# A change to a kernel

A Trainium2 kernel in raw Bass. Each change is traced through the code before it is run; then its result is given, and at the end why.

## The inputs

From the reference program:

~~~python
D_MODEL = 1024
BATCH = 1
SEQ = 512
DEPTH = 1
HEAD_DIM = 64
NSA_HEADS = 8
NSA_KV_HEADS = 2
SWA_HEADS = 8
SWA_KV_HEADS = 2
N_HEADS = NSA_HEADS + SWA_HEADS
MIX_WIDTH = N_HEADS * HEAD_DIM
CMP_LEN = 32
CMP_STRIDE = 16
CMP_HIDDEN = 128
SEL_LEN = 64
N_SEL = 16
NSA_WINDOW = 512
NSA_Q_BLOCK = 64
SWA_WINDOW = 128
SWA_Q_BLOCK = 128
D_FF = 2816
CONV_W = 3
PLE_DIM = 256
RMS_EPS = 1e-6
NEG_INF = -1e30
FORCE_BONUS = 1e6
NSA_Q_W = NSA_HEADS * HEAD_DIM
NSA_KV_W = NSA_KV_HEADS * HEAD_DIM
NSA_GATE_W = 3 * NSA_HEADS
SWA_Q_W = SWA_HEADS * HEAD_DIM
SWA_KV_W = SWA_KV_HEADS * HEAD_DIM
IN_SPLITS = [NSA_Q_W] + [NSA_KV_W] * 6 + [NSA_GATE_W, SWA_Q_W, SWA_KV_W, SWA_KV_W]
IN_WIDTH = sum(IN_SPLITS)
IN_SPLIT_POINTS = [int(v) for v in np.cumsum(IN_SPLITS)[:-1]]
GRID_W = 64
NA_HEADS = 8
NA_HEAD_DIM = 64
NA_WIDTH = NA_HEADS * NA_HEAD_DIM
NA_ROWS = 8
NA_COLS = 16
RET_HEADS = 4
RET_QK_DIM = 64
RET_V_DIM = 2 * RET_QK_DIM
RET_QK_WIDTH = RET_HEADS * RET_QK_DIM
def setup_inputs(seed=0):
    out = dict(first_inputs(seed))
    for name, value in second_inputs(seed + 1).items():
        if name != "x":
            out[name + "_2"] = value
    return out
def setup_inputs(seed=0):
    import zlib
    import numpy as np
    out = dict(_drawn_inputs(seed))
    spreads = {}
    factors = {'cmp_pe_k': 8.0,
     'cmp_pe_v': 4.998,
     'attn_post_g': 3.182,
     'mlp_pre_g': 3.063,
     'conv_b': 8.0,
     'mlp_post_g': 4.633,
     'na_rpb_2': 200.0,
     'ret_norm_gain_2': 22.544,
     'norm_mix_2': 5.492,
     'norm_mlp_2': 14.252,
     'norm_final_2': 19.153}
    for name, (base, spread) in spreads.items():
        noise = np.random.default_rng([zlib.crc32(name.encode()), seed]).standard_normal(out[name].shape)
        drawn = base * np.exp(spread * noise) if base else spread * noise
        out[name] = __import__('jax').numpy.asarray(drawn.astype(out[name].dtype))
    for name, factor in factors.items():
        out[name] = (out[name] * factor).astype(out[name].dtype)
    return out
~~~

## The kernel

This version passes the check below. Parts that the changes do not touch are left out, as marked.

~~~python
from contextlib import ExitStack
import numpy as np
import concourse.bass as bass
from concourse import mybir
F32 = mybir.dt.float32
F32R = mybir.dt.float32r
ALU = mybir.AluOpType
ACT = mybir.ActivationFunctionType
AX = mybir.AxisListType
P = 128
T = 512
EPS = 1e-6
# ... lines 13 to 23 left out
def plan():
    out = []
    def add(name, n, cols, at=0):
        out.extend((name, at + i, cols) for i in range(n))
# ... lines 28 to 32 left out
    add("w_swa", 4, 512, 2)
    for step in sorted(FILL1):
# ... lines 35 to 48 stand in the diff
    add("w_naq", 2, 512)
# ... lines 50 to 62 left out
WHERE = {(name, k): i for i, (name, k, _) in enumerate(PIECES)}
# ... lines 64 to 68 left out
    def up(self, *keys, by=1):
        self.n += by
        for k in keys:
            self.value[k] = self.n
        return self.h, by
    def at(self, key):
        return self, self.value.get(key, 0) if Sig.counting else self.value[key]
# ... lines 76 to 79 left out
    def wait_ge(self, *marks):
        for sig, v in marks:
            if self.seen.get(sig, 0) < v:
                self.seen[sig] = v
                self.op.wait_ge(sig.h, v)
class Count:
    def then_inc(self, handle, by):
        return self
    def wait_ge(self, handle, v):
        return self
    def matmul(self, *a, **k):
        return self
    def transpose(self, *a, **k):
        return self
    def activation(self, *a, **k):
        return self
    def tensor_tensor(self, *a, **k):
        return self
    def tensor_scalar(self, *a, **k):
        return self
    def scalar_tensor_tensor(self, *a, **k):
        return self
# ... lines 102 to 115 left out
        self.aps, self.free, self.had, self.of, self.out = aps, list(range(8)), {}, {}, {}
    def again(self):
        self.free, self.had = list(range(8)), {}
    def take(self, key):
        b = self.free.pop(0)
        before = self.had.get(b)
        self.had[b], self.of[key] = key, b
        return self.aps[b], [s.at(k) for s, k in self.out.get(before, ())]
    def give(self, key):
        self.free.append(self.of[key])
    def ap(self, key):
        return self.aps[self.of.get(key, 0)]
    def read(self, key, *by):
        self.out[key] = by
# ... lines 130 to 147 left out
        for kb, col in grp:
# ... lines 149 to 155 left out
        self.keys = list(keys)
    def ap(self, key):
        return self.aps[self.place[key] % len(self.aps)]
    def read(self, key, *by):
        self.out[key] = by
    def before(self, key):
        i = self.place[key] - len(self.aps)
        return [s.at(k) for s, k in self.out.get(self.keys[i], ())] if i >= 0 else []
def build(nc, ins, out):
    ctx = ExitStack()
    with ctx:
        top = [nc.sbuf_base + (-nc.sbuf_base) % 64]
        def at(name, cols, dt, addr):
            return nc.alloc_sbuf_tensor_at(name, [P, cols], dt, offset=addr)
# ... lines 170 to 181 left out
        bank = Banks([ctx.enter_context(nc.psum_tensor(f"bank{i}", [P, 512], F32)) for i in range(8)])
        RAW = [new(f"raw{i}", 512) for i in range(NRAW)]
        W = [Pair(new(f"wh{i}", 512, F32R), new(f"wl{i}", 512, F32R)) for i in range(NW)]
        r_bc, r2_bc = new("r_bc", T), new("r2_bc", T)
# ... lines 186 to 188 left out
        ones = new("ones", P)
# ... lines 190 to 196 left out
        AH, AL = at("AH", 4096, F32R, aA), at("AL", 4096, F32R, aA + 16384)
        BH, BL = at("BH", 4096, F32R, aB), at("BL", 4096, F32R, aB + 16384)
        A = [Pair(AH[:, T * i:T * (i + 1)], AL[:, T * i:T * (i + 1)]) for i in range(8)]
# ... lines 200 to 202 left out
        base = top[0]
# ... lines 204 to 225 left out
        X = new("X", 4096)
        ACC = new("ACC", 4096)
        PH, PL = new("PH", 1024, F32R), new("PL", 1024, F32R)
        a_big = [new(f"big{i}", T + 2) for i in range(6)]
        praw = new("praw", 1024)
        Pc = [Pair(PH[:, T * i:T * (i + 1)], PL[:, T * i:T * (i + 1)]) for i in range(2)]
# ... lines 232 to 234 left out
        SILU = [at(f"silu{i}", T, F32, a_v2 + 2048 * i) for i in range(2)]
# ... lines 236 to 244 left out
        aR = region(6144)
        dpn, w896 = at("dpn", 896, F32, aR + 12288), at("w896", 896, F32, aR + 15872)
        RQ, RK, NQ, NK, T1 = [], [], [], [], []
        for j in range(2):
            o = aR + 12288 * j
            RQ.append(Pair(at(f"rqa{j}", T, F32R, o), at(f"rqb{j}", T, F32R, o + 2048)))
            RK.append(Pair(at(f"rka{j}", T, F32R, o + 4096), at(f"rkb{j}", T, F32R, o + 6144)))
            for g in range(2):
# ... lines 253 to 258 stand in the diff
        def cols(n):
# ... lines 260 to 279 left out
        g_pre, g_post, g_mpre, g_mpost, g2mix, g2mlp, g2fin = (cc(8) for _ in range(7))
# ... lines 281 to 286 left out
        def chunk(t, c):
            return t[:, T * c:T * (c + 1)]
# ... lines 289 to 301 stand in the diff
        tk += [("vc", b) for b in range(4)]
        tk += [("sw", 0), ("rot", 0), ("sw", 1), ("rot", 1), ("sw", 2), ("rot", 2), ("sw", 3), ("rot", 3)]
        tk += [("gate", 0), ("gate", 1), ("hd", 0), ("hd", 1), ("naq", 0), ("gate", 2), ("gate", 3), ("hd", 2), ("hd", 3)]
        tk += [("naq", i) for i in range(1, 8)] + [("x4", "v"), ("x4", "r")]
        tk += [(k, c) for c in range(32) for k in ("rl", "rs")] + [("x5", "d")]
        tmp = Ring(a_tmp, tk)
        big = Ring(a_big, ff)
# ... lines 309 to 311 left out
        s_mm = sem("s_mm")
        s_sc = sem("s_sc")
        s_tr = sem("s_tr")
        s_pv = sem("s_pv")
        s_st = sem("s_st")
        s_cm = sem("s_cm")
        s_wh = sem("s_wh")
        s_xh = sem("s_xh")
        s_qh = sem("s_qh")
        s_th = sem("s_th")
        s_sq = sem("s_sq")
        s_ex = sem("s_ex")
        s_fn = sem("s_fn")
        s_cp = sem("s_cp")
        s_wl = sem("s_wl")
        s_xl = sem("s_xl")
# ... lines 328 to 331 left out
        s_sv = sem("s_sv")
        s_rs = sem("s_rs")
        s_ad = sem("s_ad")
        s_dv = sem("s_dv")
        s_wlg = sem("s_wlg")
        s_xlg = sem("s_xlg")
        s_adg = sem("s_adg")
        s_gp = sem("s_gp")
        s_z = sem("s_z")
# ... lines 341 to 343 left out
        s_x2 = [sem(f"s_xr{c}") for c in range(4)]
        s_p = sem("s_p")
# ... lines 346 to 395 left out
        def tensor(e):
            t = e.op
            def weights(name, k):
                i = WHERE[name, k]
                e.wait_ge(low(i))
                return W[i % NW], i
            def triple(o, w, xh, xl, wl, start, stop, skip=False):
# ... lines 403 to 409 stand in the diff
                    e.wait_ge(*free)
# ... lines 411 to 418 stand in the diff
                        e.wait_ge(ready(ks[s + j]))
                        for g in range(G):
                            c = (j * G + g) * P
                            m = triple(bs[g][:, :], w.h[:, c:c + P], x.h, x.l, w.l[:, c:c + P], s + j == 0, s + j == n - 1)
                            done = [("o", keys[g])] if s + j == n - 1 else []
# ... lines 424 to 439 left out
            def tokens(name, src, ready, N, mids):
                bs = []
# ... lines 442 to 445 left out
                for k in range(8):
# ... lines 447 to 451 left out
                    for b in range(4):
# ... lines 453 to 456 left out
                        done = [("o", (name, b))] if k == 7 else []
# ... lines 458 to 461 left out
            def sums(key, src, *ready):
                b, free = bank.take(("st", key))
                e.wait_ge(*free, *ready)
                t.matmul(b[:, :], ones[:, :], src, start=True, stop=True).then_inc(*s_st.up(key))
                bank.give(("st", key))
            def columns(key, ready):
                b, free = bank.take(("col", key))
                e.wait_ge(*free, ready, s_tab.at("tab"))
                for i in range(4):
# ... lines 471 to 482 stand in the diff
                e.wait_ge(*free, s_rs.at((key, "diag")))
                t.matmul(b[:, :], ones[:, :], tmp.ap((key, "d"))[:, 0:T], start=True, stop=True).then_inc(*s_st.up(("bk", key)))
                bank.give(("bk", key))
            e.wait_ge(s_z.at("ones"))
# ... lines 487 to 633 left out
            for i in range(2):
                keys = [("wo", 4 * i + g) for g in range(4)]
# ... lines 636 to 651 stand in the diff
                def act_ready(k, c0=c0):
                    return s_xlg.at(("ff", c0 + k))
                for i in range(2):
                    keys = [("dn", gi, 4 * i + g) for g in range(4)]
                    product("w_dn1", 16 * gi + n * i, B, act_ready, range(n), 4, 1, keys)
# ... lines 657 to 681 stand in the diff
                                          })
            for b in range(4):
                bank.give(("w_vret", b))
            def s_part(p, jb):
                bs = []
# ... lines 687 to 719 left out
            def spread(h):
                b, free = bank.take(("hb", h))
                e.wait_ge(*free, s_rs.at(("hd", h)))
                t.matmul(b[:, :], ones[:, :], tmp.ap(("hd", h))[:, 0:T], start=True, stop=True).then_inc(*s_st.up(("hb", h)))
                bank.give(("hb", h))
# ... lines 725 to 817 left out
            for i in range(2):
                keys = [("xo", 4 * i + g) for g in range(4)]
# ... lines 820 to 822 left out
            def x4(k):
                return s_xl.at(("x4", k))
            for gi in range(4):
# ... lines 826 to 832 stand in the diff
                    return s_xlg.at(("up", 8 * gi + k))
                for i in range(2):
                    keys = [("xd", gi, 4 * i + g) for g in range(4)]
# ... lines 836 to 842 stand in the diff
            made = [0]
            def hi(upto):
                while made[0] <= min(upto, N_PIECES - 1):
                    i = made[0]
                    made[0] += 1
                    n = PIECES[i][2]
                    e.wait_ge(s_raw[i % NRAW].at(i))
                    if i >= NW:
                        e.wait_ge(s_mm.at(("p", i - NW)))
                    a.activation(W[i % NW].h[:, 0:n], RAW[i % NRAW][:, 0:n], ACT.Copy).then_inc(*s_wh.up(i))
            def ahead(name, k, n):
                for i in range(n - 1):
                    hi(WHERE[name, k + i] + 4)
# ... lines 856 to 868 stand in the diff
                k = key if key[0] == "hn" else key[0]
                e.wait_ge(s_st.at(k), *tmp.before(kr), s_z.at("ones"))
                a.activation(r0[:, 0:T], b[:, :], ACT.Ln, bias=eps, scale=1.0 / 128 if key[0] == "hn" else 1.0 / 1024).then_inc(*s_fn.up((k, "ln")))
                e.wait_ge(s_fn.at((k, "ln")))
                a.activation(r0[:, 0:T], r0[:, 0:T], ACT.Exp, scale=-0.5).then_inc(*s_fn.up((k, "r0")))
# ... lines 874 to 882 stand in the diff
                    a.activation(dst.h, src, ACT.Copy).then_inc(*s_xh.up((key, c)))
                else:
                    a.activation(dst.h, src, ACT.Copy, scale=scale).then_inc(*s_xh.up((key, c)))
# ... lines 886 to 993 left out
            for s in range(34):
# ... lines 995 to 1021 left out
                if 1 <= s <= 32:
                    u = s - 1
                    kind, j, g = unit(u)
                    if kind == "cmp":
                        e.wait_ge(s_tr.at((u, 0)), *([s_pv.at(u - 3)] if u > 8 else [s_adg.at(("n0", 7))]))
                        a.activation(pct.h[:, :], bank.ap(("tr", u, 0))[:, :], ACT.Copy).then_inc(*s_th.up((u, 0)))
                    else:
                        v = unit_before(u)
                        turned(SWA if kind == "swa" else NSA, u, PT[buf_of(u)], [s_pv.at(v)] if v >= 0 else [])
# ... lines 1031 to 1045 stand in the diff
            def conv_mid(k):
                e.wait_ge(s_sv.at(("a", k)), *tmp.before(("y", k)))
                a.activation(tmp.ap(("y", k))[:, 0:T], big.ap(k)[:, 2:T + 2], ACT.Identity, bias=conv[:, 4 * k + 3:4 * k + 4],
                             scale=conv[:, 4 * k + 2:4 * k + 3]).then_inc(*s_fn.up(("conv", k)))
# ... lines 1050 to 1058 left out
            def ff_step(c, j, c0, free):
# ... lines 1060 to 1094 left out
            def decay_exp(h):
                e.wait_ge(s_dv.at(("decay", h)))
                a.activation(GD[h][:, :], GD[h][:, :], ACT.Exp).then_inc(*s_fn.up(("decay", h)))
            c0, g0 = 0, 0
            for gi, n in enumerate(FF1):
                free = piece("w_dn1", 16 * (gi - 1) + 2 * FF1[gi - 1] - 1) if gi else piece("w_o_nsa", 7)
# ... lines 1101 to 1114 stand in the diff
                for i in range(2):
                    for j in range(n):
# ... lines 1117 to 1121 left out
                        if gi == 0 and i == 1:
                            if j == 3:
                                log_decays()
                            elif j > 3:
                                decay_exp(j - 4)
# ... lines 1127 to 1155 stand in the diff
            for b in range(4):
                e.wait_ge(s_rs.at(("col", "x3")), s_dv.at(("vc", b)), piece("w_pg", 15))
                a.activation(A[b].h, tmp.ap(("vc", b))[:, 0:T], ACT.Copy, scale=rcol[:, b:b + 1]).then_inc(*s_xh.up(("vr", b)))
# ... lines 1159 to 1175 left out
            def gate(h):
                t, sg = tmp.ap(("gate", h)), SILU[h % 2]
# ... lines 1178 to 1313 left out
            for gi in range(4):
                for i in range(2):
                    k0 = 16 * gi + 8 * i
# ... lines 1317 to 1332 left out
                for i in range(2):
                    k0 = 16 * gi + 8 * i
                    ahead("w_dn2", k0, 8)
                    if gi == 3:
                        for g in range(4):
                            c = 4 * i + g
                            square("x5", c, chunk(X, c), s_sv.at(("xd", 3, c)))
                            e.wait_ge(s_sq.at(("x5", c)))
# ... lines 1341 to 1346 stand in the diff
            def lo(upto):
                while made[0] <= min(upto, N_PIECES - 1):
                    i = made[0]
                    made[0] += 1
                    if i in ON_POOL:
                        continue
                    n, w = PIECES[i][2], W[i % NW]
                    e.wait_ge(s_wh.at(i))
                    v.tensor_tensor(w.l[:, 0:n], RAW[i % NRAW][:, 0:n], w.h[:, 0:n], ALU.subtract).then_inc(*s_wl.up(i))
            def ahead(name, k, n):
                for i in range(n - 1):
                    lo(WHERE[name, k + i] + 4)
            def behind(name, k):
                lo(WHERE[name, k] + 4)
            def split(key, c, dst, src, scale):
                e.wait_ge(s_xh.at((key, c)))
                if scale is None:
                    v.tensor_tensor(dst.l, src, dst.h, ALU.subtract).then_inc(*s_xl.up((key, c)))
                else:
                    v.scalar_tensor_tensor(out=dst.l, in0=src, scalar=scale, in1=dst.h, op0=ALU.mult,
                                           op1=ALU.subtract).then_inc(*s_xl.up((key, c)))
            def newton(key, kv, kr, scale, dst, *free):
# ... lines 1369 to 1385 left out
                v.tensor_copy(rcol, b[:, :].rearrange("p (b q) -> p b q", q=P)[:, :, 0]).then_inc(*s_rs.up(("col", key)))
                bank.read(("col", key), (s_rs, ("col", key)))
            def soon(key):
# ... lines 1389 to 1403 left out
                e.wait_ge(s_rs.at((key, 4)), *tmp.before((key, "d")), s_tab.at("tab"))
                for i in range(4):
                    m = v.tensor_scalar(d[:, P * i:P * i + P], ident[:, :], rv_out[:, i:i + 1], None, ALU.mult)
# ... lines 1407 to 1413 stand in the diff
            def scaled(key, ready, col=None, const=None):
                b, t = bank.ap(key), tmp.ap(key)
                e.wait_ge(s_mm.at(("o", key)), *tmp.before(key), ready)
# ... lines 1417 to 1600 left out
                later = FILL1.get(s, ())
# ... lines 1602 to 1607 stand in the diff
                    e.wait_ge(s_mm.at(("o", key)), s_cp.at(("wos", 7)), s_pv.at(31))
                    v.tensor_tensor(chunk(ACC, c), bank.ap(key)[:, :], chunk(acc1, c), ALU.add).then_inc(*s_sv.up(("y1", c)))
# ... lines 1610 to 1625 stand in the diff
                    x1_sum(c + 1)
                split("x1", c, A[c], chunk(X, c), g_mpre[:, c:c + 1])
# ... lines 1628 to 1638 stand in the diff
                y = tmp.ap(("y", k))
                e.wait_ge(s_fn.at(("conv", k)), s_sv.at(("a", k)))
# ... lines 1641 to 1652 left out
            def ff_step(c, j):
# ... lines 1654 to 1701 left out
            def log_decays():
                e.wait_ge(s_fn.at("lg"))
                v.tensor_scalar(lg[:, 4:8], lg[:, 4:8], -1.0, None, ALU.mult).then_inc(*s_dv.up("lg"))
            c0, g0 = 0, 0
            for gi, n in enumerate(FF1):
                for c in range(c0, c0 + n, 2):
                    for j in range(8):
                        lo(WHERE["w_gu", g0 + j] + 4)
                        if c == c0:
                            if gi and j < 4:
# ... lines 1712 to 1720 stand in the diff
                for i in range(2):
# ... lines 1722 to 1730 left out
                            decay(j - 4)
# ... lines 1732 to 1777 stand in the diff
            lo(WHERE["w_vret", 5] + 4)
            e.wait_ge(s_rs.at("x3"), s_t2.at("in"))
# ... lines 1780 to 2010 left out
            for gi in range(4):
                for i in range(2):
                    k0 = 16 * gi + 8 * i
# ... lines 2014 to 2023 left out
                        v.scalar_tensor_tensor(out=r[:, 0:T], in0=bank.ap(("up", k))[:, :], scalar=0.0, in1=r_bc[:, :], op0=ALU.max,
                                               op1=ALU.mult).then_inc(*s_sv.up(("up", k)))
                        bank.read(("up", k), (s_sv, ("up", k)))
                    behind("w_up", k0 + 7)
                for i in range(2):
                    k0 = 16 * gi + 8 * i
                    ahead("w_dn2", k0, 8)
                    for g in range(4):
                        c = 4 * i + g
                        x_add(c, ("xd", gi, c), ("xd", gi, c), s_sv.at(("xo", c) if gi == 0 else ("xd", gi - 1, c)), s_sq.at(("x4", c)),
                              s_xl.at(("x4", c)))
                        if gi == 3:
                            add_square("x5", c, r2_bc)
# ... lines 2037 to 2044 stand in the diff
            def lo(upto):
                while made and made[0] <= upto:
                    i = made.pop(0)
                    n, w = PIECES[i][2], W[i % NW]
                    e.wait_ge(s_wh.at(i))
                    g.tensor_tensor(w.l[:, 0:n], RAW[i % NRAW][:, 0:n], w.h[:, 0:n], ALU.subtract).then_inc(*s_wlg.up(i))
            def add_square(key, c, dst):
                if c:
                    e.wait_ge(s_sq.at((key, c)), s_sq.at((key, 0)), *([s_adg.at((key, c - 1))] if c > 1 else []))
                    g.tensor_tensor(dst[:, :], dst[:, :], sqr.ap((key, c))[:, 0:T], ALU.add).then_inc(*s_adg.up((key, c)))
                    sqr.read((key, c), (s_adg, (key, c)))
# ... lines 2056 to 2066 left out
            for s in range(34):
                for name, i in FILL1.get(s, ()):
                    lo(WHERE[name, i] + 4)
            e.wait_ge(s_pv.at(31))
# ... lines 2071 to 2085 stand in the diff
                    x = B[k - c0]
# ... lines 2087 to 2097 stand in the diff
                w = tmp.ap(("sw", r))
                e.wait_ge(s_cp.at(("sw", r)), s_dv.at("tables"))
                g.tensor_tensor(w[:, 0:T], w[:, 0:T], sr[:, :], ALU.mult).then_inc(*s_gp.up(("sin", r)))
# ... lines 2101 to 2112 left out
            for gi in range(4):
                for k in range(8):
                    x = A[k]
                    e.wait_ge(s_xh.at(("up", 8 * gi + k)))
                    g.tensor_tensor(x.l, tmp.ap(("rs", 8 * gi + k))[:, 0:T], x.h, ALU.subtract).then_inc(*s_xlg.up(("up", 8 * gi + k)))
            for c in (2, 5):
                e.wait_ge(s_cp.at(("r2", "x5")), s_cp.at(("xg", c)))
                g.tensor_tensor(chunk(X, c), chunk(X, c), r2_bc[:, :], ALU.mult).then_inc(*s_gp.up(("out", c)))
        def sync(e):
            d = e.op
            sent = [0]
            def load(upto):
# ... lines 2125 to 2156 left out
            e.wait_ge(s_dv.at(("ff", 21)), s_xl.at(("p", 1)))
            d.dma_start(cr[:, :], ins["cos"]).then_inc(*s_t2.up(by=16))
            d.dma_start(sr[:, :], ins["sin"]).then_inc(*s_t2.up("in", by=16))
            load(N_PIECES - 1)
            for c in range(8):
                e.wait_ge((s_gp if c in (2, 5) else s_dv).at(("out", c)))
                d.dma_start(out[:, T * c:T * (c + 1)], chunk(X, c)).then_inc(*s_out.up(("out", c), by=16))
            e.wait_ge(s_out.at(("out", 7)))
        Sig.counting = True
        for program in (tensor, scalar, vector, gpsimd, sync):
# ... lines 2167 to 2194 left out
        for k0 in range(0, K, kpp):
# ... lines 2196 to 2217 left out
    x, r2 = v[None, :] // 8, v[None, :] % 8
# ... lines 2219 to 2236 left out
    for q0, k0, nk in ((0, 0, 32), (16, 0, 48), (48, 32, 32)):
# ... lines 2238 to 2240 left out
        lo = np.clip(qc - 8, 0, 48)
# ... lines 2242 to 2250 left out
    at = np.cumsum([0, 512] + [128] * 6 + [24, 512, 128, 128])
    qn, kc, vc, ksl, vsl, kwn, vwn, gn, qs, ks, vs = (w[:, at[i]:at[i + 1]] for i in range(11))
# ... lines 2253 to 2268 left out
    parts, k0 = [], 0
# ... lines 2270 to 2287 left out
    up, dn = a["w_up_2"][0], a["w_down_2"][0]
# ... lines 2289 to 2320 left out
~~~

## The check

Each version is built for the chip and then run in the instruction-level simulator with its race detector on. The run must end, and the outputs must be finite and agree with the reference within bounds. A version can fail by a data race, a semaphore race, a deadlock, NaN or inf, wrong values, a read of memory that it has not written, or a refusal by the build. The simulator fills memory that was never written with NaN and refuses most reads of bytes that still belong to an earlier tile.

## Change 1, to the kernel above

~~~diff
--- before.py
+++ after.py
@@ -35,14 +35,17 @@
         for name, i in FILL1[step]:
             add(name, 1, 512, i)
     add("w_o_nsa", 8, 512)
+    add("w_ple", 2, 512)
     g = 0
     for i, n in enumerate(FF1):
         add("w_gu", 4 * n, 512, g)
         g += 4 * n
         add("w_dn1", 2 * n, 512, 16 * i)
+    add("w_ple", 2, 512, 2)
     for m in (0, 2):
-        add("w_ple", 2, 512, m)
-        add("w_pg", 8, 512, 4 * m)
+        for k in range(4):
+            add("w_pg", 1, 512, 4 * m + k)
+            add("w_pg", 1, 512, 4 * m + 4 + k)
     add("w_vret", 8, 512)
     add("w_ret", 8, 512)
     add("w_mid", 4, 512)
@@ -253,6 +256,7 @@
                 NQ.append(at(f"nq{j}{g}", T, F32R, o + 2048 * g))
                 NK.append(Pair(at(f"nka{j}{g}", T, F32R, o + 4096 + 4096 * g), at(f"nkb{j}{g}", T, F32R, o + 6144 + 4096 * g)))
                 T1.append(at(f"gy{j}{g}", T, F32, o + 8192 + 2048 * g))
+        EMB = [at(f"emb{c}", T, F32, aR + 2048 * c if c < 4 else base + 40960 + 2048 * (c - 4)) for c in range(8)]
         NBI = [at("nbi0", 896, F32, a_dn), new("nbi1", 896)]
         GD = [at(f"gd{h}", 896, F32, a) for h, a in enumerate((aR + 8192, aR + 20480, a_dn, top[0] - 3584))]
         used = [0]
@@ -289,13 +293,13 @@
         def half(g):
             return slice(64 * g, 64 * g + 64)
         ff = list(range(22))
-        sq_keys = [("n0", c) for c in range(1, 8)] + [("y1", c) for c in range(1, 8)] + [("x1", c) for c in range(1, 8)]
+        sq_keys = [("n0", c) for c in range(1, 8)] + [("y1", c) for c in range(1, 8)] + [("x1", c) for c in range(8)]
         sq_keys += [("y2", c) for c in range(1, 8)] + [("x3", c) for c in range(1, 8)] + [("hn", h) for h in range(4)]
         sq_keys += [("x4", c) for c in range(1, 8)] + [("x5", c) for c in range(1, 8)]
         sqr = Ring([at(f"sqr{i}", T, F32, a_sq + 2048 * i) for i in range(2)], sq_keys)
         tk = [("n0", "v"), ("n0", "r"), ("k", "s"), ("pack", 0), ("pack", 1), ("k", "sl"), ("k", "c"), ("q", 0), ("q", 1),
               ("q", 2), ("q", 3), ("q", 4), ("k", "wn"), ("q", 5), ("q", 6), ("q", 7), ("y1", "d")]
-        tk += [("x1", c) for c in range(8)] + [("x1", "v"), ("x1", "r")]
+        tk += [("x1", c) for c in range(8)] + [("x1", "d")]
         tk += [(k, c) for c in ff for k in ("y", "u")]
         tk += [("y2", "d")] + [("x2", c) for c in range(8)]
         tk += [(k, c) for c in range(8) for k in ("sg", "es")] + [("x3", "v"), ("x3", "r")]
@@ -403,7 +407,7 @@
                 t.matmul(o, w, xh, start=start, stop=False, skip_group_check=skip)
                 t.matmul(o, w, xl, start=False, stop=False, skip_group_check=skip)
                 return t.matmul(o, wl, xh, start=False, stop=stop, skip_group_check=skip)
-            def product(name, k0, src, ready, ks, G, kpp, keys, mid=None, at_k=6):
+            def product(name, k0, src, ready, ks, G, kpp, keys, mids=None):
                 bs = []
                 for key in keys:
                     b, free = bank.take(key)
@@ -411,8 +415,8 @@
                     bs.append(b)
                 n = len(ks)
                 for s in range(0, n, kpp):
-                    if mid is not None and s == at_k:
-                        mid()
+                    if mids is not None and s in mids:
+                        mids[s]()
                     w, i = weights(name, k0 + s // kpp)
                     for j in range(kpp):
                         x = src[ks[s + j]]
@@ -471,12 +475,18 @@
                     m = t.transpose(b[:, P * i:P * i + P], r_bc[:, P * i:P * i + P], ident[:, :])
                 m.then_inc(*s_st.up(("col", key)))
                 bank.give(("col", key))
-            def soon(key, ready):
+            def squares_of(key, c, src, first, last):
+                b = bank.ap(("st", key))
+                for i in range(4):
+                    m = t.matmul(b[:, i:i + 1], src[:, P * i:P * i + P], ones[:, 0:1], start=first, stop=last, skip_group_check=True)
+                m.then_inc(*s_st.up((key, "c", c), *([key] if last else [])))
+            def soon(key):
                 b, free = bank.take(("st", key))
-                e.wait_ge(*free, ready)
-                for i in range(4):
-                    m = t.matmul(b[:, i:i + 1], r2_bc[:, P * i:P * i + P], ones[:, 0:1], start=True, stop=True)
-                m.then_inc(*s_st.up(key))
+                e.wait_ge(*free, s_ad.at((key, 3)))
+                squares_of(key, 3, r2_bc, True, False)
+                for c in range(4, 8):
+                    e.wait_ge(s_sq.at((key, c)))
+                    squares_of(key, c, sqr.ap((key, c)), False, c == 7)
                 bank.give(("st", key))
             def soon_back(key):
                 b, free = bank.take(("bk", key))
@@ -636,16 +646,37 @@
                 product("w_o_nsa", 4 * i, B, nsa_out, [0, 1, 2, 3], 4, 1, keys)
                 for key in keys:
                     bank.give(key)
-            soon("y1", s_ad.at(("y1", 7)))
+            def p_ready(k):
+                return s_xl.at(("p", k))
+            def embedded(m):
+                keys = [("e", 2 * m), ("e", 2 * m + 1)]
+                product("w_ple", m, Pc, p_ready, [0, 1], 2, 2, keys)
+                for key in keys:
+                    bank.give(key)
+            embedded(0)
+            soon("y1")
+            embedded(1)
             soon_back("y1")
             def x1(k):
                 return s_xl.at(("x1", k))
+            def x1_squares(c):
+                if c == 0:
+                    b, free = bank.take(("st", "x1"))
+                    e.wait_ge(*free)
+                e.wait_ge(s_sq.at(("x1", c)))
+                squares_of("x1", c, sqr.ap(("x1", c)), c == 0, c == 7)
+                if c == 7:
+                    bank.give(("st", "x1"))
             c0, g0 = 0, 0
             for gi, n in enumerate(FF1):
                 for c in range(c0, c0 + n, 2):
                     keys = [("a", c), ("u", c), ("a", c + 1), ("u", c + 1)]
-                    product("w_gu", g0, A, x1, range(8), 4, 1, keys,
-                            (lambda: sums("x1", r_bc[:, :], s_adg.at(("x1", 7)))) if c == 0 else None, 7)
+                    between = None
+                    if c == 0:
+                        between = {k: lambda k=k: x1_squares(k - 1) for k in range(1, 8)}
+                    elif c == 2:
+                        between = {0: lambda: x1_squares(7), 2: lambda: soon_back("x1")}
+                    product("w_gu", g0, A, x1, range(8), 4, 1, keys, between)
                     g0 += 8
                     for key in keys:
                         bank.give(key)
@@ -657,25 +688,35 @@
                     for key in keys:
                         bank.give(key)
                 c0 += n
-            def p_ready(k):
-                return s_xl.at(("p", k))
-            def e_product(m):
-                product("w_ple", m, Pc, p_ready, [0, 1], 2, 2, [("e", 2 * m), ("e", 2 * m + 1)])
             def x2(k):
                 return s_xl.at(("x2", k))
-            e_product(0)
-            soon("y2", s_ad.at(("y2", 7)))
+            embedded(2)
+            soon("y2")
+            embedded(3)
             soon_back("y2")
-            e_product(1)
-            for m in range(4):
-                if m == 2:
-                    e_product(2)
-                    e_product(3)
-                keys = [("z", 2 * m), ("z", 2 * m + 1)]
-                product("w_pg", 4 * m, A, x2, range(8), 2, 2, keys)
-                for c in (2 * m, 2 * m + 1):
-                    bank.give(("z", c))
-                    bank.give(("e", c))
+            for m in (0, 2):
+                bs = []
+                for c in range(4):
+                    b, free = bank.take(("z", 2 * m + c))
+                    e.wait_ge(*free)
+                    bs.append(b)
+                for k in range(4):
+                    for h in range(2):
+                        w, i = weights("w_pg", 4 * (m + h) + k)
+                        for j in range(2):
+                            x = A[2 * k + j]
+                            e.wait_ge(x2(2 * k + j))
+                            for g in range(2):
+                                col = (2 * j + g) * P
+                                d = triple(bs[2 * h + g][:, :], w.h[:, col:col + P], x.h, x.l, w.l[:, col:col + P],
+                                           k + j == 0, k == 3 and j == 1)
+                                done = [("o", ("z", 2 * m + 2 * h + g))] if k == 3 and j == 1 else []
+                                if j == g == 1:
+                                    done.append(("p", i))
+                                if done:
+                                    d.then_inc(*s_mm.up(*done))
+                for c in range(4):
+                    bank.give(("z", 2 * m + c))
             def x3(k):
                 return s_xl.at(("x3", k))
             tokens("w_vret", B, x3, 512, {4: lambda: sums("x3", r_bc[:, :], s_adg.at(("x3", 7))),
@@ -826,7 +867,7 @@
                 for i in range(2):
                     keys = [("up", 8 * gi + 4 * i + g) for g in range(4)]
                     product("w_up", 16 * gi + 8 * i, B, x4, range(8), 4, 1, keys,
-                            (lambda: sums("x4", r_bc[:, :], s_adg.at(("x4", 7)))) if gi == i == 0 else None, 7)
+                            {7: lambda: sums("x4", r_bc[:, :], s_adg.at(("x4", 7)))} if gi == i == 0 else None)
                     for key in keys:
                         bank.give(key)
                 def up_ready(k, gi=gi):
@@ -836,7 +877,7 @@
                     product("w_dn2", 16 * gi + 8 * i, A, up_ready, range(8), 4, 1, keys)
                     for key in keys:
                         bank.give(key)
-            soon("x5", s_ad.at(("x5", 7)))
+            soon("x5")
             soon_back("x5")
         def scalar(e):
             a = e.op
@@ -856,13 +897,15 @@
             def behind(name, k):
                 hi(WHERE[name, k] + 4)
             def square(key, c, src, *ready):
-                if c == 0:
+                if c == 0 and key != "x1":
                     e.wait_ge(*ready)
-                    dst = {"n0": r_bc, "y1": r2_bc, "x1": r_bc, "y2": r2_bc, "x3": r_bc, "x4": r_bc, "x5": r2_bc}[key]
+                    dst = {"n0": r_bc, "y1": r2_bc, "y2": r2_bc, "x3": r_bc, "x4": r_bc, "x5": r2_bc}[key]
                     a.activation(dst[:, :], src, ACT.Square).then_inc(*s_sq.up((key, 0)))
                 else:
                     e.wait_ge(*ready, *sqr.before((key, c)))
                     a.activation(sqr.ap((key, c))[:, 0:T], src, ACT.Square).then_inc(*s_sq.up((key, c)))
+                    if key == "x1" or key in ("y1", "y2", "x5") and c > 3:
+                        sqr.read((key, c), (s_st, (key, "c", c)))
             def root(key):
                 kr = (*key, "r") if key[0] == "hn" else (key[0], "r")
                 r0, b = tmp.ap(kr), bank.ap(("st", key if key[0] == "hn" else key[0]))
@@ -874,9 +917,15 @@
             def soon(key):
                 e.wait_ge(s_rs.at((key, "var")))
                 a.activation(rv[:, 4:8], rv[:, 0:4], ACT.Sqrt).then_inc(*s_fn.up((key, "sqrt")))
+            def spread(key, dst):
                 e.wait_ge(s_st.at(("bk", key)))
-                a.activation(r2_bc[:, :], bank.ap(("bk", key))[:, :], ACT.Copy).then_inc(*s_cp.up(("r2", key)))
-                bank.read(("bk", key), (s_cp, ("r2", key)))
+                a.activation(dst[:, :], bank.ap(("bk", key))[:, :], ACT.Copy).then_inc(*s_cp.up(("r2", key)))
+                if key == "x1":
+                    bank.read(("bk", key), (s_cp, ("r2", key)))
+            def e_out(c):
+                e.wait_ge(s_mm.at(("o", ("e", c))))
+                a.activation(EMB[c][:, :], bank.ap(("e", c))[:, :], ACT.Copy).then_inc(*s_cp.up(("e", c)))
+                bank.read(("e", c), (s_cp, ("e", c)))
             def split(key, c, dst, src, scale, *ready):
                 e.wait_ge(*ready)
                 if scale is None:
@@ -1031,15 +1080,23 @@
                 later = FILL1.get(s, ())
             def out1(c):
                 square("y1", c, chunk(ACC, c), s_sv.at(("y1", c)))
+            e.wait_ge(s_p.at("in"), s_pv.at(31))
+            for i in range(2):
+                a.activation(Pc[i].h, chunk(praw, i), ACT.Copy).then_inc(*s_xh.up(("p", i)))
             for i in range(2):
                 ahead("w_o_nsa", 4 * i, 4)
                 for g in range(4):
                     out1(4 * i + g)
                 behind("w_o_nsa", 4 * i + 3)
+            hi(WHERE["w_ple", 0] + 4)
             soon("y1")
+            e_out(0)
+            e_out(1)
+            hi(WHERE["w_ple", 1] + 4)
+            e_out(2)
+            e_out(3)
             for c in range(8):
-                split("x1", c, A[c], chunk(X, c), g_mpre[:, c:c + 1],
-                      s_sv.at(("x1", c)) if c % 2 == 0 else s_gp.at(("x1", c)), s_sv.at(("y1", 7)), s_ad.at(("y1", 7)))
+                split("x1", c, A[c], chunk(X, c), g_mpre[:, c:c + 1], s_sv.at(("x1", c)))
                 square("x1", c, chunk(X, c))
                 if c:
                     hi(WHERE["w_gu", c - 1] + 4)
@@ -1101,14 +1158,16 @@
                 for c in range(c0, c0 + n, 2):
                     for j in range(8):
                         hi(WHERE["w_gu", g0 + j] + 4)
-                        if c == 0:
-                            if j == 7:
-                                root(("x1",))
-                        elif c == c0:
-                            if j < 4:
+                        if c == c0:
+                            if gi and j < 4:
                                 down_out(gi - 1, 4 + j)
                         elif c == 2:
-                            ff_step(c - 2, j - 1, c0, free)
+                            if j == 0:
+                                soon("x1")
+                            elif j == 2:
+                                spread("x1", r_bc)
+                            if j >= 2:
+                                ff_step(c - 2, j - 2, c0, free)
                         else:
                             ff_step(c - 2, j, c0, free)
                     g0 += 8
@@ -1127,29 +1186,28 @@
                 c0 += n
             for c in range(4, 8):
                 down_out(2, c)
-            e.wait_ge(s_p.at("in"))
-            for i in range(2):
-                a.activation(Pc[i].h, chunk(praw, i), ACT.Copy).then_inc(*s_xh.up(("p", i)))
-            ahead("w_ple", 0, 1)
-            hi(WHERE["w_ple", 0] + 4)
+            hi(WHERE["w_ple", 2] + 4)
             soon("y2")
-            hi(WHERE["w_ple", 1] + 4)
+            e_out(4)
+            e_out(5)
+            hi(WHERE["w_ple", 3] + 4)
+            e_out(6)
+            e_out(7)
             for c in range(8):
-                split("x2", c, A[c], chunk(ACC, c), None, s_dv.at(("x2", c)) if c % 2 == 0 else s_gp.at(("x2", c)),
-                      s_mm.at(("p", WHERE["w_gu", 87])))
-            for m in range(4):
-                if m == 2:
-                    hi(WHERE["w_ple", 2] + 4)
-                    hi(WHERE["w_ple", 3] + 4)
-                ahead("w_pg", 4 * m, 4)
-                for c in (2 * m, 2 * m + 1):
+                split("x2", c, A[c], chunk(ACC, c), None, s_dv.at(("x2", c)), s_mm.at(("p", WHERE["w_gu", 87])))
+                if c:
+                    hi(WHERE["w_ple", 3] + 4 + c)
+            for m in (0, 2):
+                for k in range(8):
+                    hi(WHERE["w_pg", 4 * m] + k + 4)
+                for c in range(2 * m, 2 * m + 4):
                     z, s = bank.ap(("z", c)), tmp.ap(("sg", c))
                     e.wait_ge(s_mm.at(("o", ("z", c))), *tmp.before(("sg", c)))
                     a.activation(s[:, 0:T], z[:, :], ACT.Sigmoid).then_inc(*s_fn.up(("sg", c)))
                     bank.read(("z", c), (s_fn, ("sg", c)))
                     split("x3", c, B[c], chunk(X, c), g2mix[:, c:c + 1], s_dv.at(("x3", c)), piece("w_dn1", 16 * 2 + 11))
                     square("x3", c, chunk(X, c))
-                behind("w_pg", 4 * m + 3)
+                    hi(WHERE["w_pg", 4 * m] + 8 + c - 2 * m + 4)
             ahead("w_vret", 0, 5)
             root(("x3",))
             hi(WHERE["w_vret", 6] + 4)
@@ -1341,6 +1399,7 @@
                             a.activation(chunk(X, c), chunk(X, c), ACT.Copy, scale=g2fin[:, c:c + 1]).then_inc(*s_cp.up(("xg", c)))
                     behind("w_dn2", k0 + 7)
             soon("x5")
+            spread("x5", r2_bc)
         def vector(e):
             v = e.op
             made = [0]
@@ -1407,7 +1466,7 @@
                 m.then_inc(*s_rs.up((key, "diag")))
                 tmp.read((key, "d"), (s_st, ("bk", key)))
             def add_square(key, c, dst):
-                if c:
+                if 0 < c < 4:
                     e.wait_ge(s_sq.at((key, c)), s_sq.at((key, 0)), *([s_ad.at((key, c - 1))] if c > 1 else []))
                     v.tensor_tensor(dst[:, :], dst[:, :], sqr.ap((key, c))[:, 0:T], ALU.add).then_inc(*s_ad.up((key, c)))
                     sqr.read((key, c), (s_ad, (key, c)))
@@ -1602,6 +1661,9 @@
             for name, i in later:
                 behind(name, i)
             for i in range(2):
+                e.wait_ge(s_xh.at(("p", i)))
+                v.tensor_tensor(Pc[i].l, chunk(praw, i), Pc[i].h, ALU.subtract).then_inc(*s_xl.up(("p", i)))
+            for i in range(2):
                 ahead("w_o_nsa", 4 * i, 4)
                 for g in range(4):
                     c, key = 4 * i + g, ("wo", 4 * i + g)
@@ -1610,16 +1672,18 @@
                     bank.read(key, (s_sv, ("y1", c)))
                     add_square("y1", c, r2_bc)
                 behind("w_o_nsa", 4 * i + 3)
+            lo(WHERE["w_ple", 0] + 4)
             soon("y1")
             def x1_sum(c):
-                t = tmp.ap(("x1", c))
-                e.wait_ge(s_cp.at(("r2", "y1")), *tmp.before(("x1", c)))
-                v.scalar_tensor_tensor(out=t[:, 0:T], in0=chunk(ACC, c), scalar=g_post[:, c:c + 1], in1=r2_bc[:, :], op0=ALU.mult,
+                t, b = tmp.ap(("x1", c)), bank.ap(("bk", "y1"))
+                e.wait_ge(s_st.at(("bk", "y1")), *tmp.before(("x1", c)))
+                v.scalar_tensor_tensor(out=t[:, 0:T], in0=chunk(ACC, c), scalar=g_post[:, c:c + 1], in1=b[:, :], op0=ALU.mult,
                                        op1=ALU.mult).then_inc(*s_dv.up(("x1", c)))
-                if c % 2 == 0:
-                    e.wait_ge(s_dv.at(("x1", c)), s_x2[c // 2].at("in"))
-                    v.tensor_tensor(chunk(X, c), chunk(X, c), t[:, 0:T], ALU.add).then_inc(*s_sv.up(("x1", c)))
-                    tmp.read(("x1", c), (s_sv, ("x1", c)))
+                e.wait_ge(s_dv.at(("x1", c)), s_x2[c // 2].at("in"))
+                v.tensor_tensor(chunk(X, c), chunk(X, c), t[:, 0:T], ALU.add).then_inc(*s_sv.up(("x1", c)))
+                tmp.read(("x1", c), (s_sv, ("x1", c)))
+                bank.read(("bk", "y1"), (s_dv, ("x1", 7)))
+            lo(WHERE["w_ple", 1] + 4)
             x1_sum(0)
             for c in range(8):
                 if c < 7:
@@ -1628,11 +1692,11 @@
                 if c:
                     lo(WHERE["w_gu", c - 1] + 4)
             def a_out(k):
-                e.wait_ge(s_mm.at(("o", ("a", k))), *big.before(k), s_rs.at("x1"), s_z.at("pads"))
+                e.wait_ge(s_mm.at(("o", ("a", k))), *big.before(k), s_cp.at(("r2", "x1")), s_z.at("pads"))
                 v.tensor_tensor(big.ap(k)[:, 2:T + 2], bank.ap(("a", k))[:, :], r_bc[:, :], ALU.mult).then_inc(*s_sv.up(("a", k)))
                 bank.read(("a", k), (s_sv, ("a", k)))
             def u_out(k):
-                e.wait_ge(s_mm.at(("o", ("u", k))), *tmp.before(("u", k)), s_rs.at("x1"))
+                e.wait_ge(s_mm.at(("o", ("u", k))), *tmp.before(("u", k)), s_cp.at(("r2", "x1")))
                 v.tensor_tensor(tmp.ap(("u", k))[:, 0:T], bank.ap(("u", k))[:, :], r_bc[:, :], ALU.mult).then_inc(*s_sv.up(("u", k)))
                 bank.read(("u", k), (s_sv, ("u", k)))
             def conv_1(k):
@@ -1712,9 +1776,9 @@
                                 down_out(gi - 1, 4 + j)
                         elif c == 2:
                             if j == 0:
-                                newton("x1", ("x1", "v"), ("x1", "r"), 1.0 / 1024, r_bc[:, :])
-                            else:
-                                ff_step(c - 2, j - 1)
+                                soon("x1")
+                            elif j >= 2:
+                                ff_step(c - 2, j - 2)
                         else:
                             ff_step(c - 2, j)
                     g0 += 8
@@ -1732,46 +1796,42 @@
                 c0 += n
             for c in range(4, 8):
                 down_out(2, c)
-            for i in range(2):
-                e.wait_ge(s_xh.at(("p", i)))
-                v.tensor_tensor(Pc[i].l, chunk(praw, i), Pc[i].h, ALU.subtract).then_inc(*s_xl.up(("p", i)))
-            lo(WHERE["w_ple", 0] + 4)
+            lo(WHERE["w_ple", 2] + 4)
             soon("y2")
-            lo(WHERE["w_ple", 1] + 4)
             def x2_sum(c):
-                t = tmp.ap(("x2", c))
-                e.wait_ge(s_cp.at(("r2", "y2")), *tmp.before(("x2", c)))
-                v.scalar_tensor_tensor(out=t[:, 0:T], in0=chunk(ACC, c), scalar=g_mpost[:, c:c + 1], in1=r2_bc[:, :], op0=ALU.mult,
+                t, b = tmp.ap(("x2", c)), bank.ap(("bk", "y2"))
+                e.wait_ge(s_st.at(("bk", "y2")), *tmp.before(("x2", c)))
+                v.scalar_tensor_tensor(out=t[:, 0:T], in0=chunk(ACC, c), scalar=g_mpost[:, c:c + 1], in1=b[:, :], op0=ALU.mult,
                                        op1=ALU.mult).then_inc(*s_dv.up(("y2", c)))
-                if c % 2 == 0:
-                    e.wait_ge(s_dv.at(("y2", c)))
-                    v.tensor_tensor(chunk(ACC, c), chunk(X, c), t[:, 0:T], ALU.add).then_inc(*s_dv.up(("x2", c)))
-                    tmp.read(("x2", c), (s_dv, ("x2", c)))
+                e.wait_ge(s_dv.at(("y2", c)))
+                v.tensor_tensor(chunk(ACC, c), chunk(X, c), t[:, 0:T], ALU.add).then_inc(*s_dv.up(("x2", c)))
+                tmp.read(("x2", c), (s_dv, ("x2", c)))
+                bank.read(("bk", "y2"), (s_dv, ("y2", 7)))
+            lo(WHERE["w_ple", 3] + 4)
             x2_sum(0)
             for c in range(8):
                 if c < 7:
                     x2_sum(c + 1)
                 split("x2", c, A[c], chunk(ACC, c), None)
+                if c:
+                    lo(WHERE["w_ple", 3] + 4 + c)
             def grid(ap):
                 return ap.rearrange("p (c r) -> p r c", r=8)
             def rows(ap):
                 return ap.rearrange("p (r c) -> p r c", r=8)
-            for m in range(4):
-                if m == 2:
-                    lo(WHERE["w_ple", 2] + 4)
-                    lo(WHERE["w_ple", 3] + 4)
-                ahead("w_pg", 4 * m, 4)
-                for c in (2 * m, 2 * m + 1):
-                    s, x, b = tmp.ap(("sg", c)), tmp.ap(("es", c)), bank.ap(("e", c))
-                    e.wait_ge(s_fn.at(("sg", c)), s_mm.at(("o", ("e", c))), *tmp.before(("es", c)))
-                    v.tensor_tensor(x[:, 0:T], b[:, :], s[:, 0:T], ALU.mult).then_inc(*s_dv.up(("es", c)))
-                    bank.read(("e", c), (s_dv, ("es", c)))
+            for m in (0, 2):
+                for k in range(8):
+                    lo(WHERE["w_pg", 4 * m] + k + 4)
+                for c in range(2 * m, 2 * m + 4):
+                    s, x = tmp.ap(("sg", c)), tmp.ap(("es", c))
+                    e.wait_ge(s_fn.at(("sg", c)), s_cp.at(("e", c)), *tmp.before(("es", c)))
+                    v.tensor_tensor(x[:, 0:T], EMB[c][:, :], s[:, 0:T], ALU.mult).then_inc(*s_dv.up(("es", c)))
                     tmp.read(("sg", c), (s_dv, ("es", c)))
-                    e.wait_ge(s_dv.at(("es", c)), s_gp.at(("x2", 7)))
+                    e.wait_ge(s_dv.at(("es", c)))
                     v.tensor_tensor(grid(chunk(X, c)), rows(chunk(ACC, c)), rows(x[:, 0:T]), ALU.add).then_inc(*s_dv.up(("x3", c)))
                     tmp.read(("es", c), (s_dv, ("x3", c)))
                     split("x3", c, B[c], chunk(X, c), g2mix[:, c:c + 1])
-                behind("w_pg", 4 * m + 3)
+                    lo(WHERE["w_pg", 4 * m] + 8 + c - 2 * m + 4)
             ahead("w_vret", 0, 5)
             newton("x3", ("x3", "v"), ("x3", "r"), 1.0 / 1024, r_bc[:, :])
             lo(WHERE["w_vret", 4] + 4)
@@ -2037,8 +2097,8 @@
                     behind("w_dn2", k0 + 7)
             soon("x5")
             for c in (0, 1, 3, 4, 6, 7):
-                e.wait_ge(s_cp.at(("r2", "x5")), s_cp.at(("xg", c)))
-                v.tensor_tensor(chunk(X, c), chunk(X, c), r2_bc[:, :], ALU.mult).then_inc(*s_dv.up(("out", c)))
+                e.wait_ge(s_st.at(("bk", "x5")), s_cp.at(("xg", c)))
+                v.tensor_tensor(chunk(X, c), chunk(X, c), bank.ap(("bk", "x5"))[:, :], ALU.mult).then_inc(*s_dv.up(("out", c)))
         def gpsimd(e):
             g = e.op
             made = sorted(ON_POOL)
@@ -2071,15 +2131,6 @@
             for b in a_big:
                 m = g.memset(b[:, 0:2], 0.0)
             m.then_inc(*s_z.up("pads"))
-            for c in range(8):
-                if c % 2:
-                    t = tmp.ap(("x1", c))
-                    e.wait_ge(s_dv.at(("x1", c)), s_x2[c // 2].at("in"))
-                    g.tensor_tensor(chunk(X, c), chunk(X, c), t[:, 0:T], ALU.add).then_inc(*s_gp.up(("x1", c)))
-                    tmp.read(("x1", c), (s_gp, ("x1", c)))
-                if c:
-                    add_square("x1", c - 1, r_bc)
-            add_square("x1", 7, r_bc)
             c0 = 0
             for n in FF1:
                 for k in range(c0, c0 + n):
@@ -2087,11 +2138,6 @@
                     e.wait_ge(s_xh.at(("ff", k)))
                     g.tensor_tensor(x.l, tmp.ap(("u", k))[:, 0:T], x.h, ALU.subtract).then_inc(*s_xlg.up(("ff", k)))
                 c0 += n
-            for c in range(1, 8, 2):
-                t = tmp.ap(("x2", c))
-                e.wait_ge(s_dv.at(("y2", c)))
-                g.tensor_tensor(chunk(ACC, c), chunk(X, c), t[:, 0:T], ALU.add).then_inc(*s_gp.up(("x2", c)))
-                tmp.read(("x2", c), (s_gp, ("x2", c)))
             for c in range(8):
                 add_square("x3", c, r_bc)
             def sine(r):
~~~

### Trace

1. The diff in order.
   - `plan`: `w_ple` pieces move to just before `w_gu` and just after `w_dn1`; `w_pg` pieces are interleaved.
   - `EMB`: eight new names over `aR` and `base + 40960`.
   - `sq_keys`, `tk`: ring places for `x1`.
   - `product`: `mid`/`at_k` become a `mids` dict.
   - Tensor `squares_of` and `soon`: a column sum accumulated over chunks in PSUM bank `("st", key)`.
   - Tensor body: `embedded`, `x1_squares`, `between`; the `w_pg` loop over four banks.
   - Scalar: `square`, `spread`, `e_out`, and the order of `soon`, `split` and `hi`.
   - Vector: `add_square` stops at chunk 3; `x1_sum` and `x2_sum` read the `bk` bank; `a_out` and `u_out` wait on `s_cp` `("r2", "x1")`.
   - Gpsimd: the `x1` and `x2` adds are removed.

2. The early `w_ple` pieces. `Pc[i].h` is now written by ScalarE behind `s_p.at("in")`. Vector writes `Pc[i].l` behind `s_xh.at(("p", i))`, and `embedded` waits through `p_ready` on `s_xl`. The high and low writers both precede the matmul, so `Pc` is ordered. The piece order for `y1` is `w_o_nsa`, `w_ple` 0 and 1, `w_gu`; tensor consumes `embedded(0)`, `embedded(1)`, then `w_gu` in that same order. This closes.

3. The gpsimd removal. It took away the waits `s_dv.at(("x1", c))`, `s_x2[c // 2].at("in")` and the `r_bc` sums. `x1_sum` now does all eight adds on VectorE with `e.wait_ge(s_dv.at(("x1", c)), s_x2[c // 2].at("in"))`, and signals `s_sv` `("x1", c)`. ScalarE `split` waits on exactly that mark. The old extra waits on `("y1", 7)` are covered, because `s_sv` `("x1", c)` follows `bk` of `y1`, which follows all squares. `x2` has the same shape with `s_dv`.

4. `squares_of` and the written bits. For the first chunk the loop runs `for i in range(4)` with `start=first`, and the outputs `b[:, 0:1]` to `b[:, 3:4]` lie in one bank on all four quadrants. The Trainium skill's PSUM page says a matmul with `first_mm` clears the bits of the whole 2 KiB bank in the written quadrants, leaving the data. Does that matter here? After i = 0 the bit of column 0 is set; i = 1 clears it and sets column 1; after i = 3 only column 3 has its bit. The next chunk has `start=False`: columns 0 to 2 overwrite, and column 3 adds. For `y1` the overwritten value is the sum over chunks 0 to 3, which `r2_bc` carried. About half of the sum of squares is lost for three of four token blocks. The old form used `start=True, stop=True` in each column, with nothing added later, and was immune. This is a finding of finite wrong values, provided that the run reaches the end.

5. Bank accounting. `Banks.free` has eight entries and is first in, first out; `take` pops the front and `give` appends. Call the list after the two `w_o_nsa` products p0 to p7, all given back.
   - `embedded(0)` takes p0 and p1 and gives them.
   - `soon("y1")` takes p2 and gives it.
   - `embedded(1)` takes p3 and p4; `soon_back` takes p5; all are given.
   - The list is now p6, p7, p0, p1, p2, p3, p4, p5.

   If any bank were still held at this point the list would only be shorter.

6. `w_gu` at c = 0. Keys `("a",0)`, `("u",0)`, `("a",1)`, `("u",1)` take p6, p7, p0, p1. At s = 1, `between` calls `x1_squares(0)`, which takes p2 for `("st", "x1")` and does not give it; only c == 7 gives. Through s = 7 chunks 0 to 6 are summed. After the product the four keys are given back in order, so the list is p3, p4, p5, p6, p7, p0, p1: seven entries, with p2 still held.

7. `w_gu` at c = 2. `product` first runs `for key in keys: b, free = bank.take(key)`, with `e.wait_ge(*free)` and `bs.append(b)` inside that loop, before any `mids[s]()`. The keys take p3, p4, p5 and, fourth, p6. `had[p6]` is `("a", 0)`, and `a_out` registers `bank.read(("a", k), (s_sv, ("a", k)))`. So TensorE waits for `s_sv.at(("a", 0))` before s = 0 of this product. Is the mark present at build? `again` resets `free` and `had` but keeps `out`, so a reader registered in the counting pass is known when the real tensor program is emitted.

8. Can `("a", 0)` be released without TensorE going further? `a_out(0)` waits on `s_cp.at(("r2", "x1"))`. That is raised by `spread("x1", r_bc)`, which first does `e.wait_ge(s_st.at(("bk", key)))`. `("bk", "x1")` is raised only by tensor's `soon_back("x1")`, which is `between[2]` of this same c = 2 product. Even `x1_squares(7)`, which completes `("st", "x1")` and so lets `soon("x1")` on VectorE begin, is `between[0]`, also after the takes. The cycle is therefore: TensorE at the fourth take waits for `a_out(0)`; `a_out(0)` waits for `spread`; `spread` waits for `soon_back`, later on TensorE's own queue.

9. Does anything break the cycle? The old `sums` took a bank and gave it back inside the c = 0 product, so four entries stood ahead of the c = 0 banks, and c = 2 never touched them. Here five banks are in use with three left, while c = 2 needs four. No other program raises `s_sv` `("a", 0)`, and a mark's value lies above all earlier increments of that semaphore. Later `s_sv` increments on VectorE stand behind the blocked `a_out`, whose order in VectorE's program is fixed. The rotation does not matter either: with at most seven entries free, at most three can be older than the c = 0 keys. `ff_step` is partly unseen, but `a_out`'s own wait is printed.

10. The other places, briefly. The `w_pg` loop takes four `z` banks, which are read by `Sigmoid` and registered; its piece order 4m+k, 4m+4+k matches `weights("w_pg", 4 * (m + h) + k)`. The `x2` path holds `bk` while `x2_sum` reads it, registered under `("y2", 7)`. `EMB` reuses `aR` and `base` space whose earlier tenants lie in omitted lines, so overlaps there cannot be judged. The `sqr` ring for `x1` reads back on `(s_st, (key, "c", c))`: `square("x1", 2)` waits for `x1_squares(0)`, which needs `w_gu` piece 0 and the split and square of chunk 0, so that pacing ends.

11. Weighing. Two faults stand: the cleared written bits (finite wrong numbers, visible only when the outputs are compared) and the bank cycle at the second `w_gu` group. The cycle holds on every schedule, since it rests on program order and the bank count, and it stops the run before any output exists. The forecast is that the run stops with TensorE waiting for `("a", 0)`, VectorE for `("r2", "x1")` at the latest, and ScalarE unable to reach or pass its `spread`.

Verdict before the run: it deadlocks (chance of passing: 3 in 100).

### Result

The version deadlocked.

~~~text
DeadlockException: Deadlock detected!
simulate(): machine quiescent with 23 timeline(s) still parked — deadlock:
  core 0 I-1131: parked on SemWait { wait: SyncWait { sync_type: semaphore, id: 107, ant_name: Some("s_xh"), wait_mode: sem_ge_imm, wait_value: Some(39), wait_reg: None }, receive_overhead_ns: 35 }
  core 0 I-2035: parked on SemWait { wait: SyncWait { sync_type: semaphore, id: 121, ant_name: Some("s_rs"), wait_mode: sem_ge_imm, wait_value: Some(12), wait_reg: None }, receive_overhead_ns: 8 }
  core 0 I-380: parked on SemWait { wait: SyncWait { sync_type: semaphore, id: 114, ant_name: Some("s_wl"), wait_mode: sem_ge_imm, wait_value: Some(44), wait_reg: None }, receive_overhead_ns: 0 }
[cut]
~~~

## Trying a fix

Steps 6 to 8 found this cycle. The cut message fits: `s_rs` 12 is likely `("x1", "var")`, `s_xh` 39 likely `("ff", 0)`, `s_wl` 44 likely a load behind stalled pieces. Sum and spread must precede the second group's takes. Step 4's lost columns need one `start`.

~~~diff
--- before.py
+++ after.py
@@ -479,5 +479,5 @@
                 b = bank.ap(("st", key))
                 for i in range(4):
-                    m = t.matmul(b[:, i:i + 1], src[:, P * i:P * i + P], ones[:, 0:1], start=first, stop=last, skip_group_check=True)
+                    m = t.matmul(b[:, i:i + 1], src[:, P * i:P * i + P], ones[:, 0:1], start=first and i == 0, stop=last, skip_group_check=True)
                 m.then_inc(*s_st.up((key, "c", c), *([key] if last else [])))
             def soon(key):
@@ -675,7 +675,8 @@
                     if c == 0:
                         between = {k: lambda k=k: x1_squares(k - 1) for k in range(1, 8)}
-                    elif c == 2:
-                        between = {0: lambda: x1_squares(7), 2: lambda: soon_back("x1")}
                     product("w_gu", g0, A, x1, range(8), 4, 1, keys, between)
+                    if c == 0:
+                        x1_squares(7)
+                        soon_back("x1")
                     g0 += 8
                     for key in keys:
@@ -1165,5 +1166,4 @@
                             if j == 0:
                                 soon("x1")
-                            elif j == 2:
                                 spread("x1", r_bc)
                             if j >= 2:
~~~

The sum and spread banks are given back before the first group's four, so the second group takes none that waits for `a_out(0)`. `spread` now precedes the conversion of `w_gu` piece 13, which may need a slot of the second group. One `start` per bank lets columns 1 to 3 overwrite first and add later. Risks are an unprinted reader mark on the sum bank and overlaps of `EMB` with hidden tenants; a pass is more likely than not. Chance of passing: 77 in 100.

The patched version failed with a data race.

~~~text
PsumBankConflict: PSUM bank conflict (core 0): DVE READ(bank6) and the earlier Activation READ(bank6) both use PSUM bank 6, partitions 0-31, and nothing orders them: the earlier instruction is Activation instruction #1087 and engine DVE is only synchronized with Activation instructions through #1086. Two engines may not access one 2048-byte PSUM bank within the same 32-partition quadrant at the same time, reads included and whether or not their bytes overlap (here partitions 0-127 on Activation and 0-127 on DVE): the bank is one single-ported RAM per partition and the hardware does not arbitrate. On trn2 the NEFF runs to completion and NRT reports TRAINIUM_NC_ERROR_TYPE_PSUM_COLLISION (NRT_EXEC_COMPLETED_WITH_ERR, code 1004), a colliding read can return corrupted data and a colliding Activation or DVE write is mostly dropped; measured for every pairing of a PE write, an Activation read or write and a DVE read or write in one block, clean across quadrants and across banks. Order the two with a semaphore wait, or put them on different banks. (neuron-cc's scheduler fences such pairs, in
~~~

### A second try, on top of the first

The deadlock is gone, and a fault that it hid now shows. DVE and Activation both read PSUM bank 6, with DVE synchronized only through Activation instruction #1086 while the other read is #1087; the text is cut after that. In `soon` VectorE likely waits for ScalarE's `sqrt`. The next ScalarE instruction for `x5` is `spread("x5", r2_bc)`, which reads bank `("bk", "x5")`. VectorE's output loop reads that bank behind `s_st` alone, because change 1 replaced its wait on `("r2", "x5")`. `y1` and `y2` have no `spread`, and for `x1` VectorE reads `r_bc` behind `("r2", "x1")`. The repair restores the `s_cp` wait and keeps the direct bank read; GpSimd, which cannot read PSUM, still needs `r2_bc` filled.

~~~diff
--- before.py
+++ after.py
@@ -2098,5 +2098,5 @@
             soon("x5")
             for c in (0, 1, 3, 4, 6, 7):
-                e.wait_ge(s_st.at(("bk", "x5")), s_cp.at(("xg", c)))
+                e.wait_ge(s_cp.at(("r2", "x5")), s_cp.at(("xg", c)))
                 v.tensor_tensor(chunk(X, c), chunk(X, c), bank.ap(("bk", "x5"))[:, :], ALU.mult).then_inc(*s_dv.up(("out", c)))
         def gpsimd(e):
~~~

VectorE's first read of the `x5` bank now follows ScalarE's completed copy, and that copy follows TensorE's `s_st` mark, so all three accesses are ordered. No cycle arises, since `spread` waits only for TensorE and VectorE's earlier `soon`. The conflict lies at the last norm, so little program remains after it. The open risk is the values: the column sums under a single `start`, and `EMB` over hidden tenants, are compared for the first time. Chance of passing: 87 in 100.

The patched version passed the check.

The patched version ends without deadlock or bank conflict, and its outputs agree with the reference; it was not run on a chip. That cures the faults met, though no run tested the `start` hunk alone. The patch gives up the place of `x1_squares(7)` and `soon_back("x1")` inside the second `w_gu` product, where they could not run. VectorE's `x5` reads lose only an overlap with ScalarE's copy that the PSUM bank does not allow. In try 2, "behind `s_st` alone" is false: the loop also waits on `("xg", c)`, which precedes `spread`. Its `sqrt` wait is a guess at left-out lines.

## Why change 1 failed

The rule for the deadlock comes from the code: `take` hands out the oldest bank with its readers' marks, so TensorE work that those readers need must stand before TensorE's wait on those marks, which follows the take. Before the change `sums` gave its bank back inside the first product, and VectorE's `newton` filled `r_bc` without a spread bank or more TensorE work. A chip would hang too, since the Trainium skill's page on hangs lists unsatisfiable semaphore waits as a cause; not run.

The rule for the conflict is the one in the Trainium skill's PSUM page: two engines may not access one bank and quadrant at once, reads included. Before the change ScalarE alone read the `x5` spread bank, and VectorE read `r2_bc` behind ScalarE's mark.

The written bits follow step 4's rule: a `start` clears the bits of every column in its bank and quadrants, so none may come while another column there holds a partial sum that still has products to add. The old columns each opened and closed in one matmul.

The trace in hindsight. The forecast of a deadlock was right, and steps 6 to 8 decided it. The trace missed a third fault: step 10 did not look at the `x5` output loop, where VectorE and ScalarE read one bank unordered, so the "Two faults" of step 11 fall one short. Step 10 left the `EMB` overlaps open and step 9 the unseen part of `ff_step`. The patched version keeps both as the change wrote them and passes, so neither harms the outputs in this check. Step 4's fault stands before the deadlock in TensorE's order, in `soon("y1")`, but no run compared outputs with it in place. The patched version sets the flag with `start=first and i == 0`.

To carry over. When a change keeps a bank from a rotating pool across two products, count the free banks at the next product's takes. Then check, for each bank taken and not only the oldest, whether the reader that frees it depends on work that the waiting engine does after that take; here it was the fourth bank. When a change lets a second engine access a bank and quadrant that another engine uses, check that a wait orders the two accesses, reads included.
